# A change to a kernel

A Trainium2 kernel in Tile. Each change is traced through the code before it is run; then its result is given, and at the end why.

## The inputs

From the reference program:

~~~python
D_MODEL = 2048
BATCH = 1
SEQ = 256
DEPTH = 2
CHUNK = 128
EPS = 1e-6
D_FF = 4 * D_MODEL
N_RET_LAYERS = (DEPTH + 1) // 2
N_MLSTM_LAYERS = DEPTH // 2
RET_HEADS = D_MODEL // 256
RET_DK = D_MODEL // RET_HEADS
RET_QK = RET_HEADS * RET_DK
RET_V = 2 * D_MODEL
RET_DV = RET_V // RET_HEADS
RET_IN = 2 * RET_QK + 2 * RET_V
ROPE_BASE = 10000.0
ML_HEADS = 8
ML_QK = D_MODEL // 2
ML_DQK = ML_QK // ML_HEADS
ML_V = D_MODEL
ML_DV = ML_V // ML_HEADS
ML_IN = 2 * ML_QK + 2 * ML_V + 2 * ML_HEADS
GATE_SOFTCAP = 15.0
kernel_name = "hybrid_retention_mlstm_sqrelu_sandwich"
_drawn_inputs = setup_inputs
def setup_inputs(seed: int = 0) -> dict:
    key = jax.random.key(seed)
    ks = jax.random.split(key, 12)
    f32 = jnp.float32
    x = jax.random.normal(ks[0], (BATCH, SEQ, D_MODEL), f32)
    positions = jnp.broadcast_to(jnp.arange(SEQ, dtype=jnp.int32), (BATCH, SEQ))
    norm_g = 1.0 + 0.05 * jax.random.normal(ks[1], (DEPTH, 4, D_MODEL), f32)
    ret_w_in = jax.random.normal(ks[2], (N_RET_LAYERS, D_MODEL, RET_IN), f32) * D_MODEL ** -0.5
    ret_w_out = jax.random.normal(ks[3], (N_RET_LAYERS, RET_V, D_MODEL), f32) * RET_V ** -0.5
    mlstm_w_in = jax.random.normal(ks[4], (N_MLSTM_LAYERS, D_MODEL, ML_IN), f32) * D_MODEL ** -0.5
    i_bias = 0.1 * jax.random.normal(ks[5], (N_MLSTM_LAYERS, ML_HEADS), f32)
    f_bias = jnp.linspace(3.0, 6.0, ML_HEADS, dtype=f32)[None, :] \
        + 0.1 * jax.random.normal(ks[6], (N_MLSTM_LAYERS, ML_HEADS), f32)
    mlstm_b_gate = jnp.concatenate([i_bias, f_bias], axis=-1)
    mlstm_norm_g = 1.0 + 0.05 * jax.random.normal(ks[7], (N_MLSTM_LAYERS, ML_V), f32)
    mlstm_w_out = jax.random.normal(ks[8], (N_MLSTM_LAYERS, ML_V, D_MODEL), f32) * ML_V ** -0.5
    mlp_w1 = jax.random.normal(ks[9], (DEPTH, D_MODEL, D_FF), f32) * D_MODEL ** -0.5
    mlp_w2 = jax.random.normal(ks[10], (DEPTH, D_FF, D_MODEL), f32) * D_FF ** -0.5
    return {"x": x, "positions": positions, "norm_g": norm_g,
            "ret_w_in": ret_w_in, "ret_w_out": ret_w_out,
            "mlstm_w_in": mlstm_w_in, "mlstm_b_gate": mlstm_b_gate,
            "mlstm_norm_g": mlstm_norm_g, "mlstm_w_out": mlstm_w_out,
            "mlp_w1": mlp_w1, "mlp_w2": mlp_w2}
def setup_inputs(seed=0):
    import zlib
    import numpy as np
    out = dict(_drawn_inputs(seed))
    spreads = {}
    factors = {}
    for name, (base, spread) in spreads.items():
        noise = np.random.default_rng([zlib.crc32(name.encode()), seed]).standard_normal(out[name].shape)
        drawn = base * np.exp(spread * noise) if base else spread * noise
        out[name] = jnp.asarray(drawn.astype(out[name].dtype))
    for name, factor in factors.items():
        out[name] = (out[name] * factor).astype(out[name].dtype)
    return out
~~~

## The kernel

This version passes the check below. Parts that the changes do not touch are left out, as marked.

~~~python
from contextlib import ExitStack
import numpy as np
import concourse.bass as bass
import concourse.tile as tile
from concourse import mybir
from concourse.masks import make_identity
from concourse._compat import with_exitstack
F32 = mybir.dt.float32
F32R = mybir.dt.float32r
BF16 = mybir.dt.bfloat16
I32 = mybir.dt.int32
AF = mybir.ActivationFunctionType
# ... lines 13 to 15 left out
P = 128
D = 2048
KT = D // P
S = 256
EPS = 1e-6
MAGIC = 12582912.0
TWO_PI = float(np.float32(2.0 * np.pi))
HALF = float(np.float32(0.49999997))
KA = 2
KB = 2 * KA
UN = 4 // KA
CE = KA * 512
# ... lines 28 to 33 stand in the diff
    parts, rest = [], 0.15915494309189533576888376337251436
    for _ in range(n):
        m, e = np.frexp(rest)
        p = np.ldexp(np.floor(m * 4096.0), int(e) - 12)
        parts.append(float(np.float32(p)))
# ... lines 39 to 46 stand in the diff
    work = ctx.enter_context(tc.tile_pool(name="work", bufs=1))
    small = ctx.enter_context(tc.tile_pool(name="small", bufs=3))
    dram = ctx.enter_context(tc.tile_pool(name="dram", bufs=1, space=bass.MemoryType.DRAM))
    psA = ctx.enter_context(tc.tile_pool(name="psA", bufs=4, space=PSUM))
    psB = ctx.enter_context(tc.tile_pool(name="psB", bufs=4, space=PSUM))
    ident = const.tile([P, P], F32, name="ident")
    make_identity(nc, ident)
    neg_half = const.tile([P, 4], F32, name="neg_half")
    nc.gpsimd.memset(neg_half, -0.5)
    x_sb = const.tile([P, 2, D], F32, name="x_sb")
    yacc = const.tile([P, 2, D], F32, name="yacc")
    hT = const.tile([P, KT, 2 * S], F32R, name="hT")
# ... lines 59 to 70 stand in the diff
        loads.append(load)
        if easy:
            easy_ids.add(len(loads) - 1)
        return len(loads) - 1
    def step(fn, *ids):
        steps.append((ids, fn))
    now = [0]
# ... lines 78 to 93 stand in the diff
        for i in range(KA):
            xh = xt[:, kt0 + i, t * P:(t + 1) * P]
            xl = xt[:, kt0 + i, S + t * P:S + (t + 1) * P]
            nc.tensor.matmul(ps, xh, wh[:, i], start=first and i == 0, stop=False)
            nc.tensor.matmul(ps, xh, wl[:, i], start=False, stop=False)
            nc.tensor.matmul(ps, xl, wh[:, i], start=False, stop=last and i == KA - 1)
    def mm_b(ps, xt, kt0, w, first, last):
        wh = w[0].rearrange("p (t c) -> p t c", c=256)
        wl = w[1].rearrange("p (t c) -> p t c", c=256)
        for i in range(KB):
            xh = xt[:, kt0 + i, 0:S]
            xl = xt[:, kt0 + i, S:2 * S]
            for j in range(2):
                sl = slice(j * P, (j + 1) * P)
                o = ps[j][:, 0:S]
                nc.tensor.matmul(o, wh[:, i, sl], xh, start=first and i == 0, stop=False)
                nc.tensor.matmul(o, wh[:, i, sl], xl, start=False, stop=False)
# ... lines 111 to 119 stand in the diff
                box[t] = acc_tile()
            mm_a(box[t], hT, KA * c, t, ws[0], c == 0, c == n - 1)
        if skew:
            for t in range(2):
                for c in range(n):
                    def go(ws, t=t, c=c):
                        part(t, c, ws)
                        if c == n - 1:
                            evac(box[t], t)
                    step(go, ids[c])
        else:
            for c in range(n):
                if before is not None:
                    step(lambda ws, c=c: before(c))
                def go(ws, c=c):
                    for t in range(2):
                        part(t, c, ws)
                    if c == n - 1:
# ... lines 138 to 146 stand in the diff
                if not box:
                    box.extend([acc_tile(), acc_tile()])
                mm_b(box, hT, KB * c, ws[0], c == 0, c == n - 1)
                if c == n - 1:
                    evac([b[:, 0:S] for b in box])
# ... lines 152 to 162 stand in the diff
                        if c == 0:
                            box[t] = acc_tile()
                        mm_a(box[t], z, KA * c, t, ws[0], c == 0, c == UN - 1)
                    if c < UN - 1:
                        return
                    for t in range(2):
                        dst = yacc[:, t, nb * 512:(nb + 1) * 512]
                        if first:
                            nc.scalar.copy(dst, box[t])
                        else:
                            nc.vector.tensor_tensor(dst, box[t], dst, op=ALU.add)
# ... lines 174 to 181 stand in the diff
                for c in range(UN):
                    def go(ws, t=t, nb=nb, c=c):
                        z = zt()
                        if t == 0 and nb == 0 and c == 0:
                            load_rows(state, layer, which)
                        if nb == 0 and c == 0:
                            state["ss"] = small.tile([P, 4], F32, tag="ss", name="ss")
                        if c == 0:
                            state["ps"] = acc_tile()
                        ps = state["ps"]
                        mm_a(ps, z, KA * c, t, ws[0], c == 0, c == UN - 1)
                        if c < UN - 1:
                            return
                        y = yacc[:, t, nb * 512:(nb + 1) * 512]
                        nc.vector.tensor_tensor(y, ps, y, op=ALU.add)
                        g = state["rows"][nb // 2][:, (nb % 2) * 512:(nb % 2 + 1) * 512]
                        ss = state["ss"][:, nb:nb + 1]
                        if nb < 3:
                            later(1, lambda: (square_sum(y, ss),
                                              nc.gpsimd.tensor_tensor(y, y, g, op=ALU.mult)))
                        else:
                            square_sum(y, ss)
                            r = rstd_of(state["ss"], D)
                            nc.vector.tensor_tensor(y, y, g, op=ALU.mult)
                            residual(t, r, gcol, final)
                    step(go, ids[nb][c])
    def load_rows(state, layer, which):
        rows = []
        for i, tag in enumerate(("va", "vb")):
            r = work.tile([P, 1028], F32, tag=tag, name="rows")
            nc.gpsimd.dma_start(
                out=r[:, 0:1024],
                in_=grows[layer:layer + 1, which, i * 1024:(i + 1) * 1024].partition_broadcast(P))
            rows.append(r)
        state["rows"] = rows
    def square_sum(src, acc):
        junk = work.tile([P, 512], BF16, tag="rc", name="junk")
        nc.scalar.activation(junk[:, 0:src.shape[-1]], src, AF.Square, accum_out=acc)
    def rstd_many(ss, n, k):
        m = small.tile([P, k], F32, tag="mm", name="mm")
        nc.vector.tensor_scalar(m, ss, 1.0 / n, EPS, op0=ALU.mult, op1=ALU.add)
        r = small.tile([P, k], F32, tag="rm", name="rm")
        nc.gpsimd.tensor_tensor(r, m, neg_half[:, 0:k], op=ALU.pow)
        return r
    def rstd_of(ss, n, parts=4, out=None):
        v = small.tile([P, 1], F32, tag="v", name="v")
        if parts > 1:
            nc.vector.tensor_reduce(v, ss, axis=AX.X, op=ALU.add)
            ss = v
        m = small.tile([P, 1], F32, tag="m", name="m")
        nc.vector.tensor_scalar(m, ss, 1.0 / n, EPS, op0=ALU.mult, op1=ALU.add)
        if out is None:
            out = small.tile([P, 1], F32, tag="r", name="r")
        nc.gpsimd.tensor_tensor(out, m, neg_half[:, 0:1], op=ALU.pow)
        return out
# ... lines 237 to 248 stand in the diff
        later(delays[4], lambda: norm(t))
    def turn_x(t, nb, gcol):
        transpose_split(x_sb[:, t, nb * 512:(nb + 1) * 512], hT, 4 * nb, t, gcol)
    def norm(t):
        ss = small.tile([P, 4], F32, tag="ss2", name="ss2")
        for nb in range(4):
            later(nb, lambda nb=nb: square_sum(x_sb[:, t, nb * 512:(nb + 1) * 512], ss[:, nb:nb + 1]))
        def finish():
            rstd_of(ss, D, out=rs[:, t, 0:1])
            nc.gpsimd.tensor_scalar(rs[:, t, 1:2], rs[:, t, 0:1], 0.5, None, op0=ALU.mult)
        later(5, finish)
    def row_scale():
        ps = psB.tile([P, S], F32, tag="b", name="rr")
        for t in range(2):
            nc.tensor.matmul(ps[:, t * P:(t + 1) * P], rs[:, t, 0:1].broadcast_to([P, P]), ident,
                             start=True, stop=True)
        nc.scalar.copy(rrow, ps)
    def transpose_split(src, dst, kt0, t, gcol=None):
        ps = psB.tile([P, 4, P], F32, tag="b", name="tr")
        for i in range(4):
            nc.tensor.transpose(ps[:, i, :], src[:, i * P:(i + 1) * P], ident)
        hs = slice(t * P, (t + 1) * P)
        ls = slice(S + t * P, S + (t + 1) * P)
        if gcol is None:
            h = dst[:, kt0:kt0 + 4, hs]
            nc.scalar.copy(h, ps)
            nc.vector.tensor_tensor(dst[:, kt0:kt0 + 4, ls], ps, h.bitcast(F32), op=ALU.subtract)
        else:
            for i in range(4):
                nc.scalar.mul(dst[:, kt0 + i, hs], ps[:, i, :], gcol[:, kt0 + i:kt0 + i + 1])
            for i in range(4):
                h = dst[:, kt0 + i, hs]
                g = gcol[:, kt0 + i:kt0 + i + 1]
                nc.vector.scalar_tensor_tensor(dst[:, kt0 + i, ls], ps[:, i, :], g, h.bitcast(F32),
                                               op0=ALU.mult, op1=ALU.subtract)
    def z_tile():
        return work.tile([P, 4, 2 * S], F32R, tag="zT", name="zT", bufs=2)
    cos = const.tile([P, S], F32, name="cos")
    sin = const.tile([P, S], F32, name="sin")
    inv = small.tile([P, 1], F32, tag="inv", name="inv", bufs=1)
    nc.gpsimd.dma_start(out=inv, in_=inv_freq)
    pos_i = work.tile([P, S], I32, tag="z", name="pos_i", bufs=2)
# ... lines 291 to 298 stand in the diff
        ahr = work.tile([P, S], F32R, tag="s1", name="ahr")
        nc.vector.tensor_copy(ahr, ang)
        ah = ahr.bitcast(F32)
        al = tmp("al")
        nc.vector.tensor_tensor(al, ang, ah, op=ALU.subtract)
        p = inv_two_pi_parts(5)
        acc = tmp("acc")
        rnd = tmp("rnd")
        nc.vector.tensor_scalar(acc, ah, p[4], None, op0=ALU.mult)
        for src, c in ((al, p[3]), (ah, p[3]), (al, p[2])):
            nc.vector.scalar_tensor_tensor(acc, src, c, acc, op0=ALU.mult, op1=ALU.add)
        frac = tmp("frac")
        def fold(src, c):
            nc.vector.tensor_scalar(rnd, src, c, MAGIC, op0=ALU.mult, op1=ALU.add)
            nc.vector.tensor_scalar(rnd, rnd, MAGIC, None, op0=ALU.subtract)
            nc.vector.scalar_tensor_tensor(frac, src, c, rnd, op0=ALU.mult, op1=ALU.subtract)
            nc.vector.tensor_tensor(acc, acc, frac, op=ALU.add)
        def angle(dst, shift):
            if shift:
                nc.vector.tensor_scalar(acc, acc, shift, None, op0=ALU.add)
            nc.vector.tensor_scalar(rnd, acc, MAGIC, None, op0=ALU.add)
            nc.vector.tensor_scalar(rnd, rnd, MAGIC, None, op0=ALU.subtract)
            nc.vector.tensor_tensor(frac, acc, rnd, op=ALU.subtract)
            nc.vector.tensor_scalar(frac, frac, HALF, -HALF, op0=ALU.min, op1=ALU.max)
            nc.scalar.activation(dst, frac, AF.Sin, scale=TWO_PI)
        for n, (src, c) in enumerate(((ah, p[2]), (al, p[1]), (ah, p[1]), (al, p[0]), (ah, p[0]))):
            later(2 + n, lambda src=src, c=c: fold(src, c))
        later(8, lambda: angle(sin, 0.0))
        later(9, lambda: angle(cos, 0.25))
        later(10, scale_rotary)
    def scale_rotary():
        row_scale()
        nc.vector.tensor_tensor(cos, cos, rrow, op=ALU.mult)
        nc.vector.tensor_tensor(sin, sin, rrow, op=ALU.mult)
    def spread(scores, values, turn, last):
        def go():
            values()
            later(4, lambda: turn(0))
            later(5 if last else 6, lambda: turn(1))
        return {0: scores, 2: go} if last else [scores, go]
    def retention_phase(layer):
        live = [dict() for _ in range(RH)]
        def v_evac(h):
            def go(ps, t):
                if t == 0:
                    live[h]["v"] = work.tile([P, 1028], F32, tag="va", name="v")
                nc.scalar.mul(live[h]["v"][:, t * 512:(t + 1) * 512], ps, rs[:, t, 0:1])
            return go
        def g_evac(h):
            def go(ps, t):
                if t == 0:
                    live[h]["g"] = work.tile([P, 1028], F32, tag="vb", name="g")
                nc.scalar.activation(live[h]["g"][:, t * 512:(t + 1) * 512], ps, AF.Silu,
                                     scale=rs[:, t, 0:1])
            return go
        def qk_evac(h, nm, scale):
            def go(ps):
                a = work.tile([P, 2, S], F32, tag="rc", name="rc")
                b = work.tile([P, 2, S], F32, tag="rs", name="rs")
                for j in range(2):
                    for dst, f in ((a, cos), (b, sin)):
                        if scale == 1.0:
                            nc.vector.tensor_tensor(dst[:, j], ps[j], f, op=ALU.mult)
                        else:
                            nc.vector.scalar_tensor_tensor(dst[:, j], ps[j], scale, f,
                                                           op0=ALU.mult, op1=ALU.mult)
                r = work.tile([P, 2, S], F32, tag=nm, name=nm, bufs=2)
                nc.gpsimd.tensor_tensor(r[:, 0, :], a[:, 0, :], b[:, 1, :], op=ALU.subtract)
                nc.gpsimd.tensor_tensor(r[:, 1, :], a[:, 1, :], b[:, 0, :], op=ALU.add)
                live[h][nm] = r
                if nm == "q":
                    dc = work.tile([P, 384], F32, tag="w", name="dc", bufs=2)
                    nc.gpsimd.dma_start(out=dc, in_=decay[h])
                    live[h]["dc"] = dc
            return go
        def attn(h, last=False):
            L = live[h]
            def scores():
                ps = psB.tile([P, 384], F32, tag="b", name="sc")
                for m, n0, n1, c0 in ((0, 0, 256, 0), (1, 128, 256, 256)):
                    for d in range(2):
                        nc.tensor.matmul(ps[:, c0:c0 + n1 - n0], L["k"][:, d, m * P:(m + 1) * P],
                                         L["q"][:, d, n0:n1], start=d == 0, stop=d == 1)
                pt = work.tile([P, 384], F32, tag="pt", name="pt", bufs=2)
                nc.vector.tensor_tensor(pt, ps, L["dc"], op=ALU.mult)
                L["pt"] = pt
            def values():
# ... lines 386 to 399 left out
                def scale():
                    L["z"] = []
                    for t in range(2):
                        z = work.tile([P, 512], F32, tag="z", name="z", bufs=2)
                        nc.vector.tensor_scalar(z, pv[t], mv[:, t, 0:1], r[:, t:t + 1],
                                                op0=ALU.subtract, op1=ALU.mult)
                        nc.vector.tensor_tensor(z, z, L["g"][:, t * 512:(t + 1) * 512], op=ALU.mult)
                        L["z"].append(z)
                later(1, scale)
            def turn(t):
                if t == 0:
                    L["zT"] = z_tile()
# ... lines 412 to 430 stand in the diff
        for h in range(1, RH):
            in_qk(h, attn(h - 1))
# ... lines 433 to 464 stand in the diff
                    if c == 0:
                        box.append(acc_tile()[:, 0:S])
                    wh = ws[0][0].rearrange("p (t c) -> p t c", c=P)
                    wl = ws[0][1].rearrange("p (t c) -> p t c", c=P)
                    for i in range(KG):
                        xh, xl = hT[:, KG * c + i, 0:S], hT[:, KG * c + i, S:2 * S]
                        first, last = c + i == 0, c == n - 1 and i == KG - 1
                        nc.tensor.matmul(box[0], wh[:, i], xh, start=first, stop=False)
                        nc.tensor.matmul(box[0], wh[:, i], xl, start=False, stop=False)
                        nc.tensor.matmul(box[0], wl[:, i], xh, start=False, stop=last)
                    if c == n - 1:
                        gate_math(box[0])
                if c == n - 1:
                    step(lambda ws: row_scale())
                step(go, chunk(load(c)))
        def gate_math(ps):
            tags = {"e": "s0", "u": "s1", "d": "s2", "ln": "s3", "ig": "rc", "fg": "rs", "M": "s1",
                    "bc": "s2", "a": "s0", "mo": "s3", "ab": "rs"}
            def t8(nm):
                return work.tile([P, S], F32, tag=tags[nm], name=nm)[0:8]
            one8 = work.tile([P, P], F32, tag="z", name="one8", bufs=2)[0:8]
            nc.gpsimd.memset(one8, 1.0)
            b15 = small.tile([8, 2], F32, tag="b15", name="b15", bufs=1)
            nc.vector.tensor_scalar(b15, bg_sb, 1.0 / 15.0, None, op0=ALU.mult)
            ig, fg = t8("ig"), t8("fg")
            raw = work.tile([P, S], F32, tag="s0", name="graw")
            nc.vector.tensor_tensor(raw[0:40], ps[0:40], rrow[0:40], op=ALU.mult)
            nc.scalar.activation(ig, raw[0:8, :], AF.Tanh, bias=b15[:, 0:1], scale=1.0 / 15.0)
            nc.scalar.activation(fg, raw[32:40, :], AF.Tanh, bias=b15[:, 1:2], scale=1.0 / 15.0)
            nc.vector.tensor_scalar(ig, ig, 15.0, None, op0=ALU.mult)
            nc.vector.tensor_scalar(fg, fg, 15.0, None, op0=ALU.mult)
            e, u, d = t8("e"), t8("u"), t8("d")
            nc.vector.scalar_tensor_tensor(d, fg, -1.0, fg, op0=ALU.mult, op1=ALU.max)
# ... lines 498 to 508 left out
            for c in range(2):
                sl = slice(c * P, (c + 1) * P)
# ... lines 511 to 534 left out
        def v_evac(g):
            def go(ps, t):
                if t == 0:
                    v = work.tile([P, 1028], F32, tag="va", name="v")
                    live[g]["v"] = v.rearrange("p (t h c) -> p t h c", t=2, h=2)
                    nc.gpsimd.memset(live[g]["v"][:, :, :, 256:257], 1.0)
                nc.scalar.mul(live[g]["v"][:, t, :, 0:256], ps.rearrange("p (h c) -> p h c", h=2),
                              rs[:, t, 0:1])
            return go
        def o_evac(g):
            def go(ps, t):
                if t == 0:
                    live[g]["o"] = work.tile([P, 1028], F32, tag="vb", name="o")
                o = live[g]["o"][:, t * 512:(t + 1) * 512]
                nc.scalar.activation(o, ps, AF.Tanh, scale=rs[:, t, 1:2])
                nc.gpsimd.tensor_scalar(o, o, 0.5, 0.5, op0=ALU.mult, op1=ALU.add)
            return go
        def qk_evac(g, nm, scale):
            def go(ps):
                r = work.tile([P, 2, S], F32, tag=nm, name=nm, bufs=2)
                for j in range(2):
                    if scale is None:
                        nc.vector.tensor_tensor(r[:, j], ps[j], rrow, op=ALU.mult)
                    else:
                        nc.vector.scalar_tensor_tensor(r[:, j], ps[j], scale, rrow,
                                                       op0=ALU.mult, op1=ALU.mult)
                live[g][nm] = r
            return go
        def attn(g):
# ... lines 564 to 595 left out
            def values():
# ... lines 597 to 606 left out
                for i, ps in enumerate(pv):
                    t, h = i // 2, 2 * g + i % 2
                    di = d[:, i:i + 1]
                    nc.vector.tensor_scalar(di, ps[:, 256:257], -1.0, gt["en"][:, t, h:h + 1],
                                            op0=ALU.mult, op1=ALU.max)
# ... lines 612 to 614 left out
                for i, ps in enumerate(pv):
                    junk = work.tile([P, 512], BF16, tag="rc", name="junk")
                    nc.scalar.activation(junk[:, 0:256], ps[:, 0:256], AF.Square, scale=d[:, i:i + 1],
                                         accum_out=ss[:, i:i + 1])
                def scale():
                    r = rstd_many(ss, 256.0, 4)
                    nc.gpsimd.tensor_tensor(r, r, d, op=ALU.mult)
                    def finish():
                        L["z"] = []
                        for t in range(2):
                            z = work.tile([P, 512], F32, tag="z", name="z", bufs=2)
                            for j in range(2):
                                i = 2 * t + j
                                o = L["o"][:, t * 512 + j * 256:t * 512 + (j + 1) * 256]
                                nc.vector.scalar_tensor_tensor(z[:, j * 256:(j + 1) * 256],
                                                               pv[i][:, 0:256], r[:, i:i + 1], o,
                                                               op0=ALU.mult, op1=ALU.mult)
                            L["z"].append(z)
                    later(1, finish)
                later(1, scale)
            def turn(t):
                if t == 0:
                    L["zT"] = z_tile()
                transpose_split(L["z"][t], L["zT"], 0, t, mg_sb[:, 4 * g:4 * g + 4])
            def values_next():
                values()
                if g + 1 < G:
                    live[g + 1]["load_m"]()
# ... lines 643 to 654 stand in the diff
        in_o(0)
        step(lambda ws: gate_cols())
        in_qk(0)
        for g in range(1, G):
            in_qk(g, parts[g - 1])
# ... lines 660 to 672 stand in the diff
            r = work.tile([P, 512], F32, tag="z", name="r", bufs=2)
            nc.scalar.activation(r, ps, AF.Relu, scale=rs[:, t, 0:1])
            nc.vector.tensor_tensor(r, r, r, op=ALU.mult)
            first[t] = r
        def turn():
            mids[0] = z_tile()
            for t in range(2):
                transpose_split(first[t], mids[0], 0, t)
        def evac_cols(s, half):
            def go(ps):
                if half == 0:
                    mids[s] = z_tile()
                r = work.tile([P, 2, S], F32, tag="rc", name="r")
                for j in range(2):
                    nc.vector.scalar_tensor_tensor(r[:, j], ps[j], 0.0, rrow, op0=ALU.max, op1=ALU.mult)
                r2 = work.tile([P, 2, S], F32, tag="rs", name="r2")
                nc.gpsimd.tensor_tensor(r2, r, r, op=ALU.mult)
                h = mids[s][:, 2 * half:2 * half + 2, 0:S]
                nc.scalar.square(h, r)
                nc.vector.tensor_tensor(mids[s][:, 2 * half:2 * half + 2, S:2 * S], r2, h.bitcast(F32),
                                        op=ALU.subtract)
# ... lines 694 to 708 stand in the diff
    mlp_phase(1, True)
    last_use = {}
    for n, (ids, _) in enumerate(steps):
        for i in ids:
            last_use[i] = n
    tiles = {}
    gone = split = 0
# ... lines 716 to 723 stand in the diff
    ctx.enter_context(tc.manual_schedule())
    for n, (ids, fn) in enumerate(steps):
# ... lines 726 to 732 stand in the diff
            nc.scalar.copy(wh, raw)
            wl = wp.tile([P, CE], F32R, tag="wl", name="wl")
            tiles[split] = (wh, wl)
            def low(easy=split in easy_ids, wh=wh, wl=wl, raw=raw):
                h = wh.bitcast(F32)
                cut = CE // 2 if easy else CE
                if easy:
                    nc.gpsimd.tensor_tensor(wl[:, cut:CE], raw[:, cut:CE], h[:, cut:CE], op=ALU.subtract)
                nc.vector.tensor_tensor(wl[:, 0:cut], raw[:, 0:cut], h[:, 0:cut], op=ALU.subtract)
            if split in ids or n < 2:
                low()
            else:
                later(0, low)
            split += 1
        fn([tiles[i] for i in ids])
        for d in [d for d in due if d[0] <= n]:
            due.remove(d)
            d[1]()
def retention_decay():
    f = np.float32
    lg = np.log1p(-np.power(2.0, -5.0 - np.arange(RH))).astype(f)
    m = np.arange(P)[:, None]
    n = np.arange(S)[None, :]
    rel = (n - m)
# ... lines 757 to 762 stand in the diff
    f = np.float32
    c = np.ascontiguousarray
    a = {k: np.asarray(v) for k, v in inputs.items()}
# ... lines 766 to 782 stand in the diff
    nc = _bacc.Bacc("TRN2", target_bir_lowering=False, num_devices=1)
    args = [nc.dram_tensor(k, v.shape, mybir.dt.from_np(v.dtype), kind="ExternalInput").ap()
            for k, v in arrays.items()]
    out = nc.dram_tensor("out", (S, D), F32, kind="ExternalOutput").ap()
    with tile.TileContext(nc) as tc:
        trunk(tc, *args, out)
    r = _run(nc, [arrays], core_ids=[0])
    return r.results[0]["out"].reshape(1, S, D)
~~~

## The check

Each version is built for the chip and then run in the instruction-level simulator with its race detector on. The run must end, and the outputs must be finite and agree with the reference within bounds. A version can fail by a data race, a semaphore race, a deadlock, NaN or inf, wrong values, a read of memory that it has not written, or a refusal by the build. The simulator fills memory that was never written with NaN and refuses most reads of bytes that still belong to an earlier tile. Tile gives a tile its slot at its first write; tiles of one tag take their slots in the order in which the code first writes them, while other ready work may be reordered; a deadlock over slots is found when the kernel is built.

## Change 1, to the kernel above

~~~diff
--- before.py
+++ after.py
@@ -28,6 +28,9 @@
 KG = 4 * KA
 SPLIT = 9
 RAW = 4
+EASY = 4
+D0 = (3, 4, 6, 8, 9)
+D1 = (5, 6, 8, 10, 8)
 RH, RV, RG = 8, 4096, 8192
 MQ, MK, MV, MO, MG = 0, 1024, 2048, 4096, 6144
 def inv_two_pi_parts(n):
@@ -39,8 +42,8 @@
         rest -= p
     return parts
 @with_exitstack
-def trunk(ctx, tc, x, positions, gcols, grows, w_ri, w_ro, w_mi, b_gate, mg_cols, w_mo,
-          w1, w2, inv_freq, decay, out):
+def trunk(ctx, tc, x, xt, positions, gcols, grows, w_rqk, w_rvg, w_ro, w_mqk, w_mvo, w_mg, b_gate,
+          mg_cols, w_mo, w1a, w1b, w2, inv_freq, decay, out):
     nc = tc.nc
     const = ctx.enter_context(tc.tile_pool(name="const", bufs=1))
     wp = ctx.enter_context(tc.tile_pool(name="wp", bufs=SPLIT))
@@ -59,12 +62,17 @@
     gc_sb = const.tile([P, 2, 4, KT], F32, name="gc_sb")
     rs = const.tile([P, 2, 2], F32, name="rs")
     rrow = const.tile([P, S], F32, name="rrow")
-    def load_x(nb):
-        sl = slice(nb * 512, (nb + 1) * 512)
-        for t in range(2):
-            nc.sync.dma_start(out=x_sb[:, t, sl], in_=x[t * P:(t + 1) * P, sl])
-    load_x(0)
     nc.gpsimd.dma_start(out=gc_sb.rearrange("p a b k -> p (a b k)"), in_=gcols)
+    xt_sb = [work.tile([P, KT // 2, S], F32, tag="zT", name="xt_sb", bufs=2) for _ in range(2)]
+    def load_xt(k0, k1):
+        nc.sync.dma_start(out=xt_sb[k0 // 8][:, k0 % 8:(k1 - 1) % 8 + 1, :], in_=xt[:, k0:k1, :])
+    def load_x(t):
+        nc.sync.dma_start(out=x_sb[:, t, :], in_=x[t * P:(t + 1) * P, :])
+    load_xt(0, 2)
+    mg_sb = const.tile([P, KT], F32, name="mg_sb")
+    nc.gpsimd.dma_start(out=mg_sb, in_=mg_cols)
+    bg_sb = const.tile([8, 2], F32, name="bg_sb")
+    nc.gpsimd.dma_start(out=bg_sb, in_=b_gate)
     loads, steps = [], []
     easy_ids = set()
     def chunk(load, easy=False):
@@ -78,16 +86,8 @@
     due = []
     def later(delay, fn):
         due.append((now[0] + delay, fn))
-    def load_a(w, k0, c0):
-        def go(raw):
-            nc.sync.dma_start(out=raw.rearrange("p (t c) -> p t c", c=512),
-                              in_=w[k0:k0 + KA * P, c0:c0 + 512].rearrange("(t p) c -> p t c", p=P))
-        return go
-    def load_b(w, k0, c0):
-        def go(raw):
-            nc.sync.dma_start(out=raw.rearrange("p (t c) -> p t c", c=256),
-                              in_=w[k0:k0 + KB * P, c0:c0 + 256].rearrange("(t p) c -> p t c", p=P))
-        return go
+    def load_w(w):
+        return lambda raw: nc.sync.dma_start(out=raw, in_=w)
     def mm_a(ps, xt, kt0, t, w, first, last):
         wh = w[0].rearrange("p (t c) -> p t c", c=512)
         wl = w[1].rearrange("p (t c) -> p t c", c=512)
@@ -111,9 +111,9 @@
                 nc.tensor.matmul(o, wl[:, i, sl], xh, start=False, stop=last and i == KB - 1)
     def acc_tile():
         return psA.tile([P, 512], F32, tag="acc", name="acc")
-    def block_a(w, c0, evac, skew=False, easy=False, before=None):
+    def block_a(w, evac, skew=False, easy=False, before=None):
         n = KT // KA
-        ids = [chunk(load_a(w, KA * P * c, c0), easy) for c in range(n)]
+        ids = [chunk(load_w(w[c]), easy and c < EASY) for c in range(n)]
         box = {}
         def part(t, c, ws):
             if c == 0:
@@ -138,9 +138,9 @@
                         for t in range(2):
                             evac(box[t], t)
                 step(go, ids[c])
-    def block_b(w, c0, evac, between=()):
+    def block_b(w, evac, between=()):
         n = KT // KB
-        ids = [chunk(load_b(w, KB * P * c, c0)) for c in range(n)]
+        ids = [chunk(load_w(w[c])) for c in range(n)]
         box = []
         for c in range(n):
             def go(ws, c=c):
@@ -152,11 +152,11 @@
             step(go, ids[c])
             if (c + 1) % UN == 0 and c // UN < len(between):
                 step(lambda ws, f=between[c // UN]: f())
-    def out_slice(w, k0, zt, first, between={}):
+    def out_slice(w, zt, first, between={}):
         for nb in range(4):
             box = {}
             for c in range(UN):
-                i = chunk(load_a(w, k0 + KA * P * c, 512 * nb))
+                i = chunk(load_w(w[nb, c]))
                 def go(ws, nb=nb, c=c, box=box):
                     z = zt()
                     for t in range(2):
@@ -174,8 +174,8 @@
                 step(go, i)
                 if UN * nb + c in between:
                     step(lambda ws, f=between[UN * nb + c]: f())
-    def out_last(w, k0, zt, layer, which, gcol, final):
-        ids = [[chunk(load_a(w, k0 + KA * P * c, 512 * nb)) for c in range(UN)] for nb in range(4)]
+    def out_last(w, zt, layer, which, gcol, final):
+        ids = [[chunk(load_w(w[nb, c])) for c in range(UN)] for nb in range(4)]
         state = {}
         for t in range(2):
             for nb in range(4):
@@ -237,12 +237,16 @@
     def residual(t, r, gcol, final):
         for nb in range(4):
             sl = slice(nb * 512, (nb + 1) * 512)
-            nc.vector.scalar_tensor_tensor(x_sb[:, t, sl], yacc[:, t, sl], r, x_sb[:, t, sl],
-                                           op0=ALU.mult, op1=ALU.add)
+            if final and t and nb == 0:
+                nc.scalar.mul(yacc[:, t, sl], yacc[:, t, sl], r)
+                nc.gpsimd.tensor_tensor(x_sb[:, t, sl], yacc[:, t, sl], x_sb[:, t, sl], op=ALU.add)
+            else:
+                nc.vector.scalar_tensor_tensor(x_sb[:, t, sl], yacc[:, t, sl], r, x_sb[:, t, sl],
+                                               op0=ALU.mult, op1=ALU.add)
             if final:
-                nc.sync.dma_start(out=out[t * P:(t + 1) * P, sl], in_=x_sb[:, t, sl])
+                (nc.sync if nb % 2 else nc.scalar).dma_start(out=out[t * P:(t + 1) * P, sl], in_=x_sb[:, t, sl])
         if not final:
-            pre_norm(t, gcol, (4, 5, 6, 7, 8) if t else (3, 4, 5, 6, 9))
+            pre_norm(t, gcol, D1 if t else D0)
     def pre_norm(t, gcol, delays):
         for nb in range(4):
             later(delays[nb], lambda nb=nb: turn_x(t, nb, gcol))
@@ -291,8 +295,8 @@
     nc.gpsimd.dma_start(out=pos_i, in_=positions.partition_broadcast(P))
     def make_rotary():
         def tmp(nm):
-            tag = {"ang": "s0", "al": "s2", "acc": "s3", "rnd": "rc", "frac": "rs"}[nm]
-            return work.tile([P, S], F32, tag=tag, name=nm)
+            tag = {"ang": "s0", "al": "s2", "acc": "s3", "rnd": "q", "frac": "rs"}[nm]
+            return work.tile([P, S], F32, tag=tag, name=nm, bufs=2 if tag == "q" else 1)
         ang = tmp("ang")
         nc.vector.tensor_copy(ang, pos_i)
         nc.vector.tensor_scalar(ang, ang, inv, None, op0=ALU.mult)
@@ -412,19 +416,24 @@
                 transpose_split(L["z"][t], L["zT"], 0, t)
             return spread(scores, values, turn, last)
         def in_v(h):
-            block_a(w_ri, RV + 512 * h, v_evac(h))
+            block_a(w_rvg[h], v_evac(h))
         def in_g(h):
-            block_a(w_ri, RG + 512 * h, g_evac(h))
+            block_a(w_rvg[RH + h], g_evac(h))
         def in_qk(h, between=()):
-            block_b(w_ri, 256 * h, qk_evac(h, "q", 1.0), between[0:2])
-            block_b(w_ri, 2048 + 256 * h, qk_evac(h, "k", 0.0625), between[2:4])
+            block_b(w_rqk[h], qk_evac(h, "q", 1.0), between[0:2])
+            block_b(w_rqk[RH + h], qk_evac(h, "k", 0.0625), between[2:4])
         def start(c):
-            for nb in {0: (0, 1), 2: (2,), 4: (3,)}.get(c, ()):
-                for t in range(2):
-                    turn_x(t, nb, gc_sb[:, 0, 0, :])
-            if c in (2, 4):
-                norm(c // 2 - 1)
-        block_a(w_ri, RV, v_evac(0), before=start)
+            for kt in (2 * c, 2 * c + 1):
+                src = xt_sb[kt // 8][:, kt % 8, :]
+                g = gc_sb[:, layer, 0, kt:kt + 1]
+                nc.scalar.mul(hT[:, kt, 0:S], src, g)
+                nc.vector.scalar_tensor_tensor(hT[:, kt, S:2 * S], src, g, hT[:, kt, 0:S].bitcast(F32),
+                                               op0=ALU.mult, op1=ALU.subtract)
+            if c == 0:
+                later(15, lambda: norm(0))
+                later(17, lambda: norm(1))
+        ev = v_evac(0)
+        block_a(w_rvg[0], lambda ps, t: later(8, lambda: ev(ps, t)), before=start)
         step(lambda ws: make_rotary())
         in_g(0)
         in_qk(0)
@@ -433,32 +442,23 @@
             in_v(h)
             in_g(h)
             if h < RH - 1:
-                out_slice(w_ro, 512 * (h - 1), lambda h=h: live[h - 1]["zT"], h == 1)
-        out_slice(w_ro, 512 * (RH - 2), lambda: live[RH - 2]["zT"], False, attn(RH - 1, True))
-        out_last(w_ro, 512 * (RH - 1), lambda: live[RH - 1]["zT"], layer, 1,
+                out_slice(w_ro[h - 1], lambda h=h: live[h - 1]["zT"], h == 1)
+        out_slice(w_ro[RH - 2], lambda: live[RH - 2]["zT"], False, attn(RH - 1, True))
+        out_last(w_ro[RH - 1], lambda: live[RH - 1]["zT"], layer, 1,
                  gc_sb[:, layer, 2, :], False)
     def mlstm_phase(layer):
         G = 4
         live = [dict() for _ in range(G)]
         gt = {}
-        mg_sb = const.tile([P, KT], F32, name="mg_sb")
-        bg_sb = const.tile([8, 2], F32, name="bg_sb")
-        def consts(ws=None):
-            nc.gpsimd.dma_start(out=mg_sb, in_=mg_cols)
-            nc.gpsimd.dma_start(out=bg_sb, in_=b_gate)
-        step(consts)
         def gates():
             n = KT // KG
             box = []
             def load(c):
                 def go(raw):
-                    nc.gpsimd.memset(raw, 0.0)
+                    nc.vector.memset(raw, 0.0)
                     rv = raw.rearrange("p (t c) -> p t c", c=P)
                     for i in range(2):
-                        nc.sync.dma_start(
-                            out=rv[:, :, 32 * i:32 * i + 8],
-                            in_=w_mi[KG * P * c:KG * P * (c + 1), MG + 8 * i:MG + 8 * i + 8].rearrange(
-                                "(t p) c -> p t c", p=P))
+                        nc.sync.dma_start(out=rv[:, :, 32 * i:32 * i + 8], in_=w_mg[c, i])
                 return go
             for c in range(n):
                 def go(ws, c=c):
@@ -643,12 +643,12 @@
             L["load_m"] = load_m
             return spread(scores, values_next, turn, g == G - 1)
         def in_v(g, skew=False):
-            block_a(w_mi, MV + 512 * g, v_evac(g), skew, skew)
+            block_a(w_mvo[g], v_evac(g), skew, skew)
         def in_o(g):
-            block_a(w_mi, MO + 512 * g, o_evac(g))
+            block_a(w_mvo[4 + g], o_evac(g))
         def in_qk(g, between=()):
-            block_b(w_mi, MQ + 256 * g, qk_evac(g, "q", None), between[0:2])
-            block_b(w_mi, MK + 256 * g, qk_evac(g, "k", float(np.float32(128.0 ** -0.5))), between[2:4])
+            block_b(w_mqk[g], qk_evac(g, "q", None), between[0:2])
+            block_b(w_mqk[4 + g], qk_evac(g, "k", float(np.float32(128.0 ** -0.5))), between[2:4])
         parts = [attn(g) for g in range(G)]
         in_v(0, skew=True)
         gates()
@@ -660,13 +660,13 @@
             in_v(g)
             in_o(g)
             if g < G - 1:
-                out_slice(w_mo, 512 * (g - 1), lambda g=g: live[g - 1]["zT"], g == 1)
-        out_slice(w_mo, 512 * (G - 2), lambda: live[G - 2]["zT"], False, parts[G - 1])
-        out_last(w_mo, 512 * (G - 1), lambda: live[G - 1]["zT"], layer, 1,
+                out_slice(w_mo[g - 1], lambda g=g: live[g - 1]["zT"], g == 1)
+        out_slice(w_mo[G - 2], lambda: live[G - 2]["zT"], False, parts[G - 1])
+        out_last(w_mo[G - 1], lambda: live[G - 1]["zT"], layer, 1,
                  gc_sb[:, layer, 2, :], False)
     def mlp_phase(layer, final):
         NS = 16
-        a, b = w1[layer], w2[layer]
+        a, b = w1b[layer], w2[layer]
         mids = [None] * NS
         first = {}
         def evac_rows(ps, t):
@@ -694,15 +694,15 @@
             return go
         def in_slice(s, between=()):
             for half in range(2):
-                block_b(a, 512 * s + 256 * half, evac_cols(s, half), between[2 * half:2 * half + 2])
-        block_a(a, 0, evac_rows, skew=True, easy=True)
+                block_b(a[2 * (s - 1) + half], evac_cols(s, half), between[2 * half:2 * half + 2])
+        block_a(w1a[layer], evac_rows, skew=True, easy=True)
         in_slice(1, [row_scale, turn])
         for s in range(2, NS):
-            out_slice(b, 512 * (s - 2), lambda s=s: mids[s - 2], s == 2)
+            out_slice(b[s - 2], lambda s=s: mids[s - 2], s == 2)
             in_slice(s)
-        out_slice(b, 512 * (NS - 2), lambda: mids[NS - 2], False)
+        out_slice(b[NS - 2], lambda: mids[NS - 2], False)
         nxt = None if final else gc_sb[:, layer + 1, 0, :]
-        out_last(b, 512 * (NS - 1), lambda: mids[NS - 1], layer, 3, nxt, final)
+        out_last(b[NS - 1], lambda: mids[NS - 1], layer, 3, nxt, final)
     retention_phase(0)
     mlp_phase(0, False)
     mlstm_phase(1)
@@ -716,8 +716,11 @@
     loaded = [0]
     def load_to(end):
         for i in range(loaded[0], min(end, len(loads))):
-            if 1 <= i <= 3:
-                load_x(i)
+            before = {1: (2, 4), 2: (4, 8), 4: (8, 12), 6: (12, 16)}
+            if i in before:
+                load_xt(*before[i])
+            if i in (8, 10):
+                load_x(i // 2 - 4)
             tiles[i] = wp.tile([P, CE], F32, tag="raw", name="raw", bufs=RAW)
             loads[i](tiles[i])
             loaded[0] = i + 1
@@ -726,7 +729,7 @@
         now[0] = n
         while gone < len(loads) and last_use[gone] < n:
             gone += 1
-        while split < len(loads) and split < gone + SPLIT and (n or not split):
+        while split < len(loads) and split < min(gone + SPLIT, (n + 1) // 2 if n < 16 else len(loads)):
             load_to(split + RAW)
             raw = tiles[split]
             wh = wp.tile([P, CE], F32R, tag="wh", name="wh")
@@ -757,6 +760,18 @@
     full = np.exp((np.maximum(rel, 0).astype(f)[None] * lg[:, None, None]).astype(np.float64))
     full = np.where(rel >= 0, full, 0.0).astype(f)
     return np.ascontiguousarray(np.concatenate([full, full[:, :, 0:P]], axis=2))
+def columns_a(w):
+    k, n = w.shape
+    return np.ascontiguousarray(w.reshape(k // (KA * P), KA, P, n // 512, 512).transpose(3, 0, 2, 1, 4)).reshape(
+        n // 512, k // (KA * P), P, CE)
+def columns_b(w):
+    k, n = w.shape
+    return np.ascontiguousarray(w.reshape(k // (KB * P), KB, P, n // 256, 256).transpose(3, 0, 2, 1, 4)).reshape(
+        n // 256, k // (KB * P), P, CE)
+def rows_a(w):
+    k, n = w.shape
+    return np.ascontiguousarray(w.reshape(k // 512, UN, KA, P, n // 512, 512).transpose(0, 4, 1, 3, 2, 5)).reshape(
+        k // 512, n // 512, UN, P, CE)
 def kernel(**inputs):
     import concourse.bacc as _bacc
     from concourse.bass_utils import run_bass_kernel_spmd as _run
@@ -766,17 +781,22 @@
     steps01 = np.arange(P, dtype=f) * (f(1) / f(P - 1))
     arrays = {
         "x": c(a["x"].reshape(S, D)),
+        "xt": c(a["x"].reshape(S, KT, P).transpose(2, 1, 0)),
         "positions": c(a["positions"].reshape(S)),
         "gcols": c(a["norm_g"].reshape(2, 4, KT, P).transpose(3, 0, 1, 2).reshape(P, 2 * 4 * KT)),
         "grows": c(a["norm_g"]),
-        "w_ri": c(a["ret_w_in"][0]),
-        "w_ro": c(a["ret_w_out"][0]),
-        "w_mi": c(a["mlstm_w_in"][0]),
+        "w_rqk": columns_b(a["ret_w_in"][0][:, 0:RV]),
+        "w_rvg": columns_a(a["ret_w_in"][0][:, RV:]),
+        "w_ro": rows_a(a["ret_w_out"][0]),
+        "w_mqk": columns_b(a["mlstm_w_in"][0][:, 0:MV]),
+        "w_mvo": columns_a(a["mlstm_w_in"][0][:, MV:MG]),
+        "w_mg": c(a["mlstm_w_in"][0][:, MG:].reshape(KT // KG, KG, P, 2, 8).transpose(0, 3, 2, 1, 4)),
         "b_gate": c(a["mlstm_b_gate"].reshape(2, 8).T),
         "mg_cols": c(a["mlstm_norm_g"].reshape(KT, P).T),
-        "w_mo": c(a["mlstm_w_out"][0]),
-        "w1": c(a["mlp_w1"]),
-        "w2": c(a["mlp_w2"]),
+        "w_mo": rows_a(a["mlstm_w_out"][0]),
+        "w1a": np.stack([columns_a(w[:, 0:512])[0] for w in a["mlp_w1"]]),
+        "w1b": np.stack([columns_b(w[:, 512:]) for w in a["mlp_w1"]]),
+        "w2": np.stack([rows_a(w) for w in a["mlp_w2"]]),
         "inv_freq": (10000.0 ** (-steps01.astype(np.float64))).astype(f).reshape(P, 1),
         "decay": retention_decay(),
     }
~~~

### Trace

1. The diff, in its order.
- Constants: `EASY`, `D0`, `D1`.
- `trunk` takes prepacked weights plus `xt`.
- Start: `xt_sb` is two tiles of tag `"zT"`; `load_xt` is new and `load_x` now loads one t; `mg_sb` and `bg_sb` load early.
- `load_w` replaces `load_a` and `load_b`; `block_a`, `block_b`, `out_slice` and `out_last` index packed arrays.
- `residual`: the final t=1 nb=0 slice goes to ScalarE and GpSimd; output DMAs alternate queues; the pre-norm delays change.
- `make_rotary`: `rnd` moves to tag `"q"`.
- `start` builds `hT` from `xt_sb`; head 0's v evacuation waits 8 steps.
- The gates' memset moves to VectorE, and `w_mg` is packed.
- `load_to` and the split limit change; the host packs the arrays.

2. Do the packed indices name the same weights? `columns_a` gives (n/512, 8, 128, 1024) with a row ordered (t, c512), matching `"p (t c) -> p t c", c=512`. `columns_b` gives four 256-wide rows, as `mm_b` reads. `rows_a` row is 512·s + 256·c + 128·t + p, the old `k0 + KA * P * c`. Offsets: RG − RV = 4096 gives block 8, `w_rvg[RH + h]`; k at 2048 gives `w_rqk[RH + h]`; MK = 1024 gives block 4; MO − MV = 2048 gives block 4. In the MLP, (512s + 256half − 512)/256 = 2(s−1)+half, up to 29 of 30 blocks. These agree.

3. `w_mg`: reshape (2, 8, 128, 2, 8), transposed to (2, 2, 128, 8, 8), so `w_mg[c, i]` is [128, 8, 8], equal to `rv[:, :, 32i:32i+8]`. The VectorE memset covers all of `raw`, and the DMA overlaps those bytes, so Tile orders the two. The order of `arrays` equals the parameter order of `trunk`: 19 names, matched one by one.

4. Are `xt_sb` bytes written before `start` reads them? `(k1 - 1) % 8 + 1` gives 0:2, 2:4, 4:8, then 0:4 and 4:8 of the second tile. Steps alternate: `start(c)` at n=2c, `go` at n=2c+1. At n=0 the limit is 0, and kt 0,1 came from `load_xt(0, 2)`. At n=1 split 0 calls `load_to(4)`: kt 2–7. At n=3 `load_to(5)` brings kt 8–11 for step 8. At n=7 `load_to(7)` brings kt 12–15 for step 12. At n=15 the limit is 8, so chunk 7 is ready for `go(7)`. Every chunk used exists.

5. `x_sb`: i=8 loads t=0 at n=11 and i=10 loads t=1 at n=15. `norm(0)` is due at 15; its sums are issued from 16 and `finish` at 20. `norm(1)` is due at 17 and `finish` at 22. The delayed `ev` is due at 15+8=23, after both `rs` columns. `g_evac` is at 24 and `scale_rotary` at 26, and the first q evacuation at 28. All follow `rs`.

6. Does holding v's PSUM exhaust psA? v holds two of four slots to step 23; g takes two at 17; q wants two at 25, after v's evacuation is issued. No cycle there.

7. Tags. `rnd` lives from step 18 to 25 in one `"q"` slot; the first q tile is written at 28. The `"rc"` junk of the norms (steps 16–21) no longer meets `rnd`. `xt_sb` tiles are 8·256·4 = 8192 bytes, `z_tile` 4·512·4 = 8192, so tag `"zT"` does not grow. Their last read is step 14, long before a `z_tile`.

8. The split burst. Question: at n=16 the limit becomes gone+9 = 17, so splits 8–16 run in one step with ids (), and `split in ids or n < 2` is false. Each `low` is put off to the end of the step, yet raw 12 (written in `load_to(13)` for split 9) needs the slot of raw 8, which `low(8)` still reads. Formerly such a burst came at n=1, with `low()` immediate. Is it a cycle? The DMA of raw 12 on sync waits for `low(8)` on VectorE (and on GpSimd where easy; these chunks are not). `low(8)` needs only raw 8 and copy wh8 on ScalarE, issued ahead of copy wh12. VectorE reaches it after `make_rotary`'s operations, which need `pos_i` and `inv`, not a later copy.

9. Continuing: raw 13 waits for `low(9)`, which needs copy 9; raw 16 waits for `low(12)`, which needs copy 12, raw 12 and `low(8)`. All edges run to smaller chunk numbers. The wh slots: eight freed by steps up to 15 plus the ninth are enough for nine. ScalarE's square sums sit behind copy 16 and nothing in the chain waits on them. So each engine's own order is acyclic. A builder that insisted on a single global program order would stop here; since ready work on other engines may go around a blocked first write, it need not.

10. Pre-norm delays. With T0 the t=0 residual and T1 = T0+8, t=0 turns end at T0+8 = T1; the next skew block starts at T1+1, also for the mLSTM, where the removed `step(consts)` cost one step. `norm(0)` at T1+1 finishes at T1+6, before the evacuation at T1+8. The t=1 turns are at T1+5, 6, 8, 10; parts start at T1+9 and reach kt 12 at T1+15. `norm(1)` finishes at T1+13, the evacuation is at T1+16.

11. `residual`, final: `nc.scalar.mul` with the [P, 1] `r`, then a GpSimd add with all operands in SBUF, legal. The output DMA from the scalar queue reads `x_sb` after that add by Tile's tracking. `mg_sb` and `bg_sb` are written once near the start. The new `hT` writes use ScalarE and VectorE on SBUF, with h before the subtraction.

12. Weighing: values, sizes and write-before-read all close. The riskiest new access is the raw 12 load at n=16 against the deferred `low(8)`; it closes because `later(0, low)` reads only chunk 8's tiles and nothing it waits on lies behind raw 12. A slot deadlock at build stays the main residual risk. The forecast is a pass.

Verdict before the run: it passes the check (chance of passing: 73 in 100).

### Result

The version passed the check.

## Why change 1 passed

A near version deadlocked:

~~~text
DeadlockException: Deadlock detected!
Tile junk_407 (needed by I-408, InstActivation from kernel.py::219) is waiting for a slot of tag 'rc' of pool 'work' (bufs=1); all of that tag's slots are held by rnd_348.
Tile raw_436 (needed by I-437, InstDMACopy from kernel.py::90) is waiting for a slot of tag 'raw' (without tag= or offset=, a tile's tag is its name) of pool 'wp' (bufs=4); all of that tag's slots are held by raw_330, raw_335, raw_384, raw_412.
[cut]
~~~

From that version to this one:

~~~diff
--- before.py
+++ after.py
@@ -296,6 +296,6 @@
     def make_rotary():
         def tmp(nm):
-            tag = {"ang": "s0", "al": "s2", "acc": "s3", "rnd": "rc", "frac": "rs"}[nm]
-            return work.tile([P, S], F32, tag=tag, name=nm)
+            tag = {"ang": "s0", "al": "s2", "acc": "s3", "rnd": "q", "frac": "rs"}[nm]
+            return work.tile([P, S], F32, tag=tag, name=nm, bufs=2 if tag == "q" else 1)
         ang = tmp("ang")
         nc.vector.tensor_copy(ang, pos_i)
~~~

The easiest place to break is the single `"rc"` slot (bufs=1) in `work`. `start` now queues `later(15, lambda: norm(0))` and `later(17, lambda: norm(1))`, so the `junk` tiles of `square_sum`, tag `"rc"`, are written in steps 16 to 20. `make_rotary` runs at step 16; its first `fold` writes `rnd` at 18 and `angle(cos, 0.25)` last uses it at 25. At 18 that `fold` stands in `due` ahead of the first sum of `norm(1)`, so with both on `"rc"` that `junk` must wait for `rnd`.

The differing lines are the tag map and the `bufs` of the tile made from it. With `"rnd": "rc"` the build reported `junk_407` waiting on `rc`, held by `rnd_348`. The way back is likely ScalarE: the Sin of `angle(sin, 0.0)` stands after the blocked Square, and `angle(cos, 0.25)` cannot overwrite `frac` before that Sin reads it. The `raw` wait likely follows, since `nc.scalar.copy(wh, raw)` queues there too; the cut message names no full cycle.

With `"rnd": "q"`, bufs=2, `rnd` ends at 25 and the first q tile comes at 28. The earlier kernel kept `"rc"` safely because its norms ran at `c in (2, 4)`, before `rnd`. The rule, that a tag's slot is reused only when its holder is released, comes from the message.

On a chip. No chip run of this version is shown, and a pass in the simulator leaves that open.

The trace in hindsight. The forecast was right. Step 7 decides it: it gives `rnd` steps 18 to 25, the first q tile 28, and says the junk no longer meets `rnd`. It does not follow what sharing would do, and step 12 names raw 12 against the deferred `low(8)` as the riskiest access instead.

One count is false: step 7, "steps 16–21". `norm(1)` runs at 17 and its last sum is due at 20, so the range is 16 to 20.

Step 9 rested on each engine's own order being acyclic and on ready work on other engines going around a blocked first write; the pass shows that the burst at step 16 builds.

To carry over. When a change moves deferred work to later steps, list for each bufs=1 tag the first write and last use of every tile in step numbers, and look for a tile whose release waits, directly or through other engines, for work that stands behind the next tile's first write on that write's engine.
